# A change to a kernel

A Trainium2 kernel in Tile. Each change is traced through the code before it is run; then its result is given, and at the end why.

## The inputs

From the reference program:

~~~python
D_MODEL = 1024
BATCH = 1
SEQ = 256
DEPTH = 2
POOL_WINDOWS = (2, 4, 8, 16)
POOL_GROUPS = len(POOL_WINDOWS)
POOL_GROUP_DIM = D_MODEL // POOL_GROUPS
POOL_WIDTH = POOL_GROUPS * POOL_GROUP_DIM
ATTN_GROUPS = ((128, 1), (512, 4), (2048, 16))
HEADS_PER_GROUP = 4
N_HEADS = HEADS_PER_GROUP * len(ATTN_GROUPS)
HEAD_DIM = D_MODEL // 8
ATTN_WIDTH = N_HEADS * HEAD_DIM
ATTN_OUT = HEADS_PER_GROUP * HEAD_DIM
Q_BLOCK = 64
NEG_INF = -1e30
N_BUCKETS = 32
MAX_DISTANCE = 1024
D_FF = ((8 * D_MODEL // 3 + 255) // 256) * 256
CONV_WIDTH = 3
EPS = 1e-6
SPLITS = [int(s) for s in np.cumsum([POOL_WIDTH, ATTN_WIDTH, ATTN_WIDTH, ATTN_WIDTH, D_MODEL])]
IN_WIDTH = POOL_WIDTH + 3 * ATTN_WIDTH + 2 * D_MODEL
kernel_name = "hybrid_pool_dilated_attn_convffn_encoder"
_drawn_inputs = setup_inputs
def setup_inputs(seed: int = 0) -> dict:
    key = jax.random.key(seed)
    ks = jax.random.split(key, 16)
    f32 = jnp.float32
    def nrm(k, shape, scale):
        return jax.random.normal(k, shape, f32) * scale
    return {
        "x": nrm(ks[0], (BATCH, SEQ, D_MODEL), 1.0),
        "w_in": nrm(ks[1], (DEPTH, D_MODEL, IN_WIDTH), D_MODEL ** -0.5),
        "w_pool": nrm(ks[2], (DEPTH, POOL_GROUPS, POOL_GROUP_DIM, POOL_GROUP_DIM), POOL_GROUP_DIM ** -0.5),
        "pool_scale": 1.0 + nrm(ks[3], (DEPTH, POOL_WIDTH), 0.02),
        "w_a": nrm(ks[4], (DEPTH, POOL_WIDTH, D_MODEL), POOL_WIDTH ** -0.5),
        "w_b": nrm(ks[5], (DEPTH, ATTN_OUT, D_MODEL), ATTN_OUT ** -0.5),
        "w_o": nrm(ks[6], (DEPTH, D_MODEL, D_MODEL), D_MODEL ** -0.5),
        "norm1": 1.0 + nrm(ks[7], (DEPTH, D_MODEL), 0.02),
        "norm2": 1.0 + nrm(ks[8], (DEPTH, D_MODEL), 0.02),
        "w_up": nrm(ks[9], (DEPTH, D_MODEL, 2 * D_FF), D_MODEL ** -0.5),
        "conv_w": nrm(ks[10], (DEPTH, CONV_WIDTH, D_FF), CONV_WIDTH ** -0.5),
        "conv_b": nrm(ks[11], (DEPTH, D_FF), 0.01),
        "w_down": nrm(ks[12], (DEPTH, D_FF, D_MODEL), D_FF ** -0.5),
        "rel_bias": nrm(ks[13], (N_BUCKETS, N_HEADS), 0.2),
        "norm_f": 1.0 + nrm(ks[14], (D_MODEL,), 0.02),
    }
def setup_inputs(seed=0):
    import zlib
    import numpy as np
    out = dict(_drawn_inputs(seed))
    spreads = {}
    factors = {'pool_scale': 4.464,
     'norm1': 3.899,
     'norm2': 2.82,
     'conv_b': 8.0,
     'rel_bias': 3.55,
     'norm_f': 2.887}
    for name, (base, spread) in spreads.items():
        noise = np.random.default_rng([zlib.crc32(name.encode()), seed]).standard_normal(out[name].shape)
        drawn = base * np.exp(spread * noise) if base else spread * noise
        out[name] = __import__('jax').numpy.asarray(drawn.astype(out[name].dtype))
    for name, factor in factors.items():
        out[name] = (out[name] * factor).astype(out[name].dtype)
    return out
~~~

## The kernel

This version passes the check below. Parts that the changes do not touch are left out, as marked.

~~~python
from contextlib import ExitStack
import numpy as np
import concourse.bass as bass
import concourse.tile as tile
from concourse import mybir
from concourse._compat import with_exitstack
from concourse.masks import make_identity
F32 = mybir.dt.float32
F32R = mybir.dt.float32r
AF = mybir.ActivationFunctionType
ALU = mybir.AluOpType
AX = mybir.AxisListType
P = 128
D = 1024
S = 256
DEPTH = 2
KD = D // P
HD = 128
HPG = 4
NG = 3
NH = HPG * NG
AW = NH * HD
DFF = 2816
NF = DFF // P
EPS = 1e-6
NEG = -(2.0**100)
WINDOWS = (2, 4, 8, 16)
PAD = 8
C_Q, C_K, C_V, C_GP, C_GA = 1024, 1024 + AW, 1024 + 2 * AW, 1024 + 3 * AW, 2048 + 3 * AW
NT = 5
WARM = (5, 1)
PAIRS = (0, 1)
TABLE = (3, 4, 5, 14)
POOLED = {15: 0, 17: 1, 19: 2, 21: 3}
ORDER = "a0 g0 v0 a1 g1 a2 g2 a3 g3 a4 g4 r5 d0 d1 d2 d3 d4"
RING = 16
TWOS = (16, 20, 24, 28, 32, 36, 39, 43, 47, 51, 55)
VISITS = {
    "score": ((1, 2), (3, 4), (5, 6), (7, 8)), "expo": (3, 5, 8, 10), "norm": (4, 6, 9, 11),
    "turn": (5, 7, 10, 12), "parts": (13, 14, 19, 20), "weigh": (15, 16, 20, 21),
}
HALVES = (slice(0, 512), slice(512, D))
SEGMENTS = (HALVES, (slice(0, 512), slice(512, 768), slice(768, D)))
def _buckets(rel):
    n = -rel
    ret = (n < 0).astype(np.int32) * 16
    n = np.abs(n)
    large = 8 + (np.log(np.maximum(n, 1) / 8) / np.log(1024 / 8) * 8).astype(np.int32)
    large = np.minimum(large, 15)
    return (ret + np.where(n < 8, n, large)).astype(np.int32)
# ... lines 51 to 63 left out
def _edge_table():
    rows = []
    for w in WINDOWS:
        h = w // 2
        left = [w / (i + h) for i in range(h)]
        right = [w / (S - i + h) for i in range(S - h + 1, S)]
        rows.append(left + right + [1.0] * (16 - w + 1))
    return np.asarray(rows, np.float32).reshape(1, 64)
def moving(w, cc):
    c, c0 = divmod(cc.start, 512)
    n = cc.stop - cc.start
    w = w[:, c * 512 : c * 512 + 512].rearrange("p (a b) -> p b a", a=2)
    return w[:, c0 // 2 : (c0 + n) // 2, :]
def home(a, cc):
    c, c0 = divmod(cc.start, 512)
    n = cc.stop - cc.start
    a = a[:, c * 512 : c * 512 + 512].rearrange("p (a b) -> p a b", a=2)
    return a[:, :, c0 // 2 : (c0 + n) // 2]
def halves_of(a):
    return a.rearrange("p (a b) -> p a b", a=2)
def sorted_out(ps):
    return ps.rearrange("p (b a) -> p a b", a=2)
class Weights:
    RAW, BUFS, LOOK = 3, 5, 3
    def __init__(self, tc, pool, idle):
        self.tc, self.nc, self.pool, self.idle = tc, tc.nc, pool, idle
        self.loads, self.pieces = [], []
        self.n_loaded, self.n_split, self.n_got = 0, 0, 0
        self.raw, self.split = {}, {}
        self.live = set()
        self.behind, self.n_behind = (), 0
        self.n_scaled, self.gains = 0, None
        self.due = 0
    def add(self, src, shape, cuts, tag=None):
        n = len(self.loads)
        self.loads.append((src, shape, tag))
        return [(n, cut, c_shape) for cut, c_shape in cuts]
    def use(self, pieces, slots=()):
        slots = list(slots) + [None] * len(pieces)
        self.pieces += [p + (slot,) for p, slot in zip(pieces, slots)]
    def load(self, upto):
        while self.n_loaded < min(upto, len(self.loads)):
            src, shape, tag = self.loads[self.n_loaded]
            name = f"raw{self.n_loaded}"
            if tag is None:
                t = self.pool.tile([P, *shape], F32, tag="raw", bufs=self.RAW, name=name)
            else:
                t = self.idle.tile([P, *shape], F32, tag=tag, name=name)
# ... lines 112 to 116 left out
    def load_by(self, n):
        src, shape, tag = self.loads[self.n_loaded]
        name = f"raw{self.n_loaded}"
        if tag is None:
            t = self.pool.tile([P, *shape], F32, tag="raw", bufs=self.RAW, name=name)
        else:
            t = self.idle.tile([P, *shape], F32, tag=tag, name=name)
        self.raw[self.n_loaded] = t
# ... lines 125 to 129 left out
    def reach(self, n):
        free = self.RAW
        while n < len(self.loads):
            free -= self.loads[n][2] is None
            n += 1
            if not free:
                break
        while n < len(self.loads) and self.loads[n][2] is not None:
            n += 1
        return n
    def queue_behind(self, insts, n):
        self.behind, self.n_behind = insts, self.n_split + n
    def _split(self, upto):
# ... lines 143 to 145 left out
        while self.n_split < len(self.pieces):
# ... lines 147 to 152 left out
            self.load(n + 1)
            with ExitStack() as queued:
                if i < self.n_behind:
                    for inst in self.behind:
                        queued.enter_context(self.tc.issue_after(inst.ins))
                for part in self.open_next():
                    for make in part:
                        make()
            self.due = max(self.due, self.reach(n))
    def open_next(self):
        nc, i = self.nc, self.n_split
        n, cut, shape, slot = self.pieces[i]
        if slot is None:
            self.live.add(i)
            h, l = (
                self.pool.tile([P, *shape], F32R, tag=tag, bufs=self.BUFS, name=f"{tag}{i}")
                for tag in ("wh", "wl")
            )
        else:
            tag, part, of = (*slot, 0, 1)[:3]
            if part == 0:
                self.shared = self.idle.tile([P, of, 2, *shape], F32R, tag=tag, name=f"{tag}{i}")
# ... lines 175 to 183 left out
        def scaled(j):
            k = i // 2 * shape[0] + j
            g = self.gains[:, k : k + 1]
            return (
                lambda: nc.scalar.activation(h[:, j], src[:, j], AF.Copy, scale=g),
                lambda: nc.vector.scalar_tensor_tensor(
                    out=l[:, j], in0=src[:, j], scalar=g, in1=h[:, j].bitcast(F32),
                    op0=ALU.mult, op1=ALU.subtract,
                ),
            )
        return [scaled(j) for j in range(shape[0])]
    def get(self, look=LOOK):
        i = self.n_got
        self.n_got += 1
        self._split(i + 1 + look)
        return i, self.split[i]
    def ahead(self, n):
        self._split(self.n_got + n)
    def free(self, i):
        self.live.discard(i)
@with_exitstack
def encoder(ctx, tc, x, w_in, w_pool, pool_scale, w_a, w_b, w_o, norm1, norm2, w_up, conv_w,
            conv_b, w_down, rel_bias, norm_f, onehot, edges, out):
    nc = tc.nc
    const = ctx.enter_context(tc.tile_pool(name="const", bufs=1))
    wpool = ctx.enter_context(tc.tile_pool(name="weights", bufs=1))
    big = ctx.enter_context(tc.tile_pool(name="big", bufs=1))
    sm = ctx.enter_context(tc.tile_pool(name="small", bufs=2))
    acc = ctx.enter_context(tc.tile_pool(name="acc", bufs=4, space=bass.MemoryType.PSUM))
    mmp = ctx.enter_context(tc.tile_pool(name="mmp", bufs=4, space=bass.MemoryType.PSUM))
    dram = ctx.enter_context(tc.tile_pool(name="dram", bufs=1, space=bass.MemoryType.DRAM))
    W = Weights(tc, wpool, big)
    def cols(w, c0):
        src = w[:, c0 : c0 + 256].rearrange("(k p) c -> p k c", p=P)
        return W.add(
            src, (8, 256), [((lambda t, j=j: t[:, :, j * P : (j + 1) * P]), (8, P)) for j in (0, 1)]
        )
    def rows(w, r0, n=2, c0=0, width=1024, tag=None, pieces=2):
        src = w[r0 : r0 + n * P, c0 : c0 + width].rearrange("(k p) c -> p k c", p=P)
        h = n // pieces
        return W.add(
            src, (n, width), [((lambda t, j=j: t[:, j * h : (j + 1) * h, :]), (h, width)) for j in range(pieces)],
            tag,
        )
# ... lines 228 to 241 left out
        def half_of(w, c0, half, n):
            for j in range(n):
                W.use(rows(w, j * 512, 4, c0 + half.start, 512))
# ... lines 245 to 271 left out
        slots = (("v1",), ("ybig",), ("at2",))
# ... lines 273 to 297 left out
    h = const.tile([P, 2, D], F32, name="h")
    xv = x[0].rearrange("(m t) d -> m t d", t=2)
    def gain(src):
        g = sm.tile([P, 2 * D], F32, tag="gain", bufs=1, name="gain")[:, 0:D]
        nc.sync.dma_start(out=g, in_=src.partition_broadcast(P))
        return g
    ident = const.tile([P, P], F32, name="ident")
    mhalf = const.tile([P, 1], F32, name="mhalf")
    gcol = const.tile([P, KD], F32, name="gcol")
    def begin():
        loads = [W.load_by(n) for n in (4, 4, 2, 2)]
        def part_of_x(t, c):
            nc.sync.dma_start(out=h[:, t, c], in_=xv[:, t, c])
        first, second, others = slice(0, 256), slice(256, 512), slice(512, D)
        rows8 = sm.tile([KD, P], F32, tag="gain", bufs=1, name="grows")
# ... lines 313 to 327 left out
        ones = sm.tile([P, P], F32, tag="s", name="ones")
        nc.vector.memset(ones, 1.0)
        nc.scalar.copy(out=sm.tile([P, 1], F32, tag="rz", name="table"), in_=ones[:, 0:1])
        make_identity(nc, ident)
        nc.vector.memset(mhalf, -0.5)
        ps = mmp.tile([P, P], F32, tag="mm", name="gain_ps")
# ... lines 334 to 336 left out
        ps = mmp.tile([P, P], F32, tag="mm", name="warm_ps")
        return lambda: warm(ps, ones, WARM[1])
    def warm(ps, a, n):
        for _ in range(n):
            nc.tensor.matmul(ps, a, a, start=True, stop=True)
    prm = const.tile([P, DEPTH, 96], F32, name="prm")
    hps = const.tile([P, DEPTH, 8], F32, name="hps")
    edge = const.tile([P, 4, 16], F32, name="edge")
    def load_params():
        nc.sync.dma_start(out=edge.rearrange("p a b -> p (a b)"), in_=edges[0].partition_broadcast(P))
        for l in range(DEPTH):
            rowst = sm.tile([96, P], F32, tag="s", name="prow")
            nc.sync.dma_start(out=rowst[0:66, :], in_=conv_w[l].rearrange("w (f p) -> (w f) p", p=P))
            nc.sync.dma_start(out=rowst[66:88, :], in_=conv_b[l].rearrange("(f p) -> f p", p=P))
            nc.sync.dma_start(out=rowst[88:96, :], in_=pool_scale[l].rearrange("(f p) -> f p", p=P))
            pt = mmp.tile([P, 512], F32, tag="mm", name="prm_ps")
            nc.tensor.transpose(pt[:, :96], rowst, ident[:96, :96])
            nc.vector.tensor_copy(prm[:, l, :], pt[:, :96])
            nc.vector.tensor_scalar_mul(hps[:, l, :], prm[:, l, 88:96], 0.5)
    bt = const.tile([P, HPG, NT * P], F32, name="bt")
    def load_bias():
        oh = big.tile([P, NT * 256], F32, tag="ybig", name="onehot_sb")
        nc.gpsimd.memset(oh, 0.0)
        rb = sm.tile([P, P], F32, tag="s", name="rb")
# ... lines 361 to 369 left out
        rr = big.tile([P, P], F32R, tag="xn", name="rr")
# ... lines 371 to 374 left out
        ohr = [
            big.tile([P, n], F32R, tag=tag, name="onehot_r") for tag, n in (("q0", 1024), ("k0", 256))
# ... lines 377 to 380 left out
    def build_bias(rr, ohr):
        fsb = big.tile([96, NT * 256], F32, tag="q1", name="fsb")
        for c0, groups in ((0, (0, 0)), (512, (0, 1)), (1024, (2,))):
            width = 256 * len(groups)
            ps = acc.tile([P, 512], F32, tag="acc", name="f_ps")
# ... lines 386 to 393 left out
        fd = dram.tile([1, HPG * NT * 256], F32, name="fd")
        fv = fd[0].rearrange("(h e) -> h e", h=HPG)
        for g, cc in enumerate((slice(0, 768), slice(768, 1024), slice(1024, 1280))):
# ... lines 397 to 403 left out
    def bias_of(t, hh):
        b = bt[:, hh, P - 1 :] if t else bt[:, hh, 2 * P - 1 :]
        (pstep, pn), _ = b.ap
        return bass.AP(b.tensor, b.offset, [[pstep, pn], [(2, 3)[t] * P, 2], [P, 2], [-1, P]])
    class Norm:
        def __init__(self, fin, ahead=None):
            self.fin, self.ahead = fin, ahead
            self.xn = big.tile([P, 2, D], F32, tag="xn", name="xn")
            self.ss = [sm.tile([P, 4], F32, tag="ss", name="ss") for _ in range(2)]
        def add(self, t, n, cc, ps, whole=False):
            ss, mine, ps = self.ss[t], home(h[:, t], cc), sorted_out(ps)
            junk = halves_of(sm.tile([P, 512], F32, tag="s", name="junk")[:, 0 : cc.stop - cc.start])
# ... lines 416 to 425 left out
            if cc.stop == D:
                r = sm.tile([P, 1], F32, tag="rstd", name="rstd")
# ... lines 428 to 430 left out
    def to_channels(x2, psum, g):
        tag = "acc" if psum is acc else "mm"
        def fin(t, r, xn):
# ... lines 434 to 439 left out
            for n in range(2):
                pt = psum.tile([P, 4, P], F32, tag=tag, name="xt_ps")
# ... lines 442 to 455 left out
    def store(t, r, xn):
        ov = out[0].rearrange("(m t) d -> m t d", t=2)
        b = slice(736, D)
        for c in (slice(0, 192), slice(192, 736)):
            nc.vector.tensor_scalar_mul(xn[:, c], xn[:, c], r[:, 0:1])
            nc.sync.dma_start(out=ov[:, t, c], in_=xn[:, c])
        nc.scalar.mul(out=xn[:, b], in_=xn[:, b], mul=r[:, 0:1])
        nc.scalar.dma_start(out=ov[:, t, b], in_=xn[:, b])
        yield
    later = []
    def flush():
        while later:
            later.pop(0)()
    def chunk_mm(ps, wh, wl, xh, xl, nk):
        xh, xl = (a.rearrange("p k t m -> p k m t") for a in (xh, xl))
        for k in range(nk):
            nc.tensor.matmul(ps, wh(k), xh[:, k], start=(k == 0), stop=False)
            nc.tensor.matmul(ps, wh(k), xl[:, k], start=False, stop=False)
            nc.tensor.matmul(ps, wl(k), xh[:, k], start=False, stop=(k == nk - 1))
        return ps.rearrange("p (m t) -> p t m", t=2)
    def proj(x2):
        i, (wh, wl) = W.get()
        flush()
        ps = mmp.tile([P, S], F32, tag="mm", name="proj_ps")
        sums = chunk_mm(ps, lambda k: wh[:, k, :], lambda k: wl[:, k, :], x2[:, :, 0], x2[:, :, 1], KD)
        W.free(i)
        return sums
    def row_mm(ps, ah, al, wh, wl, first, last):
        nc.tensor.matmul(ps, ah, wh, start=first, stop=False)
        nc.tensor.matmul(ps, ah, wl, start=False, stop=False)
        nc.tensor.matmul(ps, al, wh, start=False, stop=last)
    def residual_mm(parts, n, done, hold=4, fill=None, ahead=0, seeded=False):
        ps = [[acc.tile([P, 512], F32, tag="acc", name="res_ps") for _ in range(2)] for _ in range(2)]
        def one(part, ps_, t, cc, start, stop):
            ah, al, wh, wl = part
            row_mm(ps_, ah[:, t], al[:, t], moving(wh[:, 0], cc), moving(wl[:, 0], cc), start, stop)
        held = []
# ... lines 493 to 507 left out
        if seeded:
            one_r = sm.tile([P, P], F32R, tag="u", name="one_r")
            nc.scalar.copy(out=one_r, in_=ident)
        for t in range(2):
# ... lines 512 to 514 left out
            for m, cc in enumerate(segments):
                c, c0 = divmod(cc.start, 512)
                res = ps[t][c][:, c0 : c0 + cc.stop - cc.start]
                if c0:
# ... lines 519 to 521 left out
                    res = mmp.tile([P, cc.stop - cc.start], F32, tag="mm", name="res2_ps")
# ... lines 523 to 537 left out
                if t and seeded and m == 0:
                    rest = home(h[:, t], slice(768, D))
                    hi, lo = seed = [sm.tile([P, 2, P], F32R, tag="us", name="seed") for _ in range(2)]
                    nc.vector.tensor_add(out=rest, in0=sorted_out(ps[t][1][:, 256:]), in1=rest)
                    nc.scalar.copy(out=hi, in_=rest)
                    nc.vector.tensor_sub(out=lo, in0=rest, in1=hi.bitcast(F32))
# ... lines 544 to 553 left out
    def run(gen):
        for _ in gen:
            pass
    def keep_order(engines=("PE", "Activation", "DVE")):
        traced = nc.cur_bb.bb.instructions
        first = traced[-1]
        yield
        start = next(k for k in reversed(range(len(traced))) if traced[k] is first) + 1
        before = {}
        for i in traced[start:]:
            e = i.engine.name
            if e in engines:
                if e in before:
                    info = mybir.DependencyInfo(mybir.DependencyClass.NoSync, mybir.DependencyReason.DATA)
                    tc.add_manual_dep(i, before[e].name, info, reason="source order")
                before[e] = i
    def v_tile():
        return acc.tile([P, 512], F32, tag="acc", name="v_ps")
    def v_sum(ps, x2, t, n, piece, of=4):
        _, (wh, wl) = piece
        passes = [(0, wh, 0), (0, wl, 0), (1, wh, 0), (0, wh, 1), (0, wl, 1), (1, wh, 1)]
        for m, (part, w, j) in enumerate(passes):
            nc.tensor.matmul(
                ps, x2[:, 2 * n + j, part, t, :], moving(w[:, j], HALVES[0]), start=(n + m == 0),
                stop=(n == of - 1 and m == 5),
            )
    def by_rows(x2, of, visit=None, look=W.LOOK):
        ps = [mmp.tile([P, 512], F32, tag="mm", name="rows_ps") for _ in range(2)]
        for n in range(of):
            piece = W.get(look)
            flush()
            for t in range(2):
                v_sum(ps[t], x2, t, n, piece, of)
            W.free(piece[0])
            if visit:
                visit()
        return ps
    crossed = []
    def cross(out, in_, after=0):
        for _ in range(after):
            yield
        for i in range(4):
            for j in range(4):
                a, b = slice(32 * i, 32 * i + 32), slice(32 * j, 32 * j + 32)
                crossed[:] = [nc.gpsimd.dma_start(out=out[b, i], in_=in_[a, j])]
            yield
    def blocks_in_order(a):
        return a.rearrange("p (i r t) -> p t i r", i=4, t=2)
    def turn_rows(out, ps):
        for t in range(2):
            nc.vector.transpose(
                out=out[:, :, t].rearrange("p j (a c) r -> p a c j r", a=2),
                in_=ps[t].rearrange("p (c j r a) -> p a c j r", a=2, c=2, j=4),
            )
    def blocks(out, in_):
        for i in range(4):
            for j in range(4):
                a, b = slice(32 * i, 32 * i + 32), slice(32 * j, 32 * j + 32)
                nc.vector.transpose(out=out[b, :, :, a], in_=in_[a, :, :, b])
                yield
    def two_parts(tag, name):
        return big.tile([P, KD, 2, 2, P], F32R, tag=tag, name=name)
    def values_of_x(keep_values):
        wait = begin()
        W.gains = gcol
        raw_x = [
            big.tile([P, KD, 2, P], F32R, tag=tag, name=name) for tag, name in (("xn", "xuh"), ("q1", "xul"))
        ]
        xuh, xul = raw_x
        ss = [sm.tile([P, 4], F32, tag="ss", name="ss") for _ in range(2)]
        rs = [sm.tile([P, 1], F32, tag="rstd", name="rstd") for _ in range(2)]
        def turn_x(t, c0, n=4):
            pt = mmp.tile([P, n, P], F32, tag="mm", name="xt_ps")
            for k in range(n):
                nc.tensor.transpose(pt[:, k, :], h[:, t, (c0 + k) * P : (c0 + k + 1) * P], ident)
            hi, lo = (a[:, c0 : c0 + n, t, :] for a in (xuh, xul))
            def rest():
                nc.vector.tensor_sub(out=lo, in0=pt, in1=hi.bitcast(F32))
            def keep(engine=nc.scalar.copy):
                engine(out=hi, in_=pt)
                return rest
            def copy(f):
                nc.scalar.copy(out=f[:, c0 % 4 : c0 % 4 + n, t, :], in_=pt)
            return keep, copy
        def square(t, n):
            cc = HALVES[n]
            junk = sm.tile([P, 512], F32, tag="s", name="junk")
# ... lines 641 to 644 left out
            else:
                nc.vector.scalar_tensor_tensor(
                    out=junk, in0=h[:, t, cc], scalar=1.0 / D, in1=h[:, t, cc],
                    op0=ALU.mult, op1=ALU.mult, accum_out=ss[t][:, n : n + 1],
                )
            if n == 0:
# ... lines 651 to 655 left out
        ps = [[v_tile() for _ in range(2)] for _ in range(2)]
        chunks, pieces = {}, {}
        def split(k, g):
            if k % 2 == 0:
                pieces[k, g] = W.n_split
                chunks[k, g], chunks[k + 1, g] = W.open_next()
            hi, lo = chunks[k, g]
            hi()
            return lo
        def both(k, g):
            return split(k, g)()
        def product(k, g, t, kind):
            wh, wl = W.split[pieces[k // 2 * 2, g]]
            a, w = {"hh": (xuh, wh), "lh": (xul, wh), "hl": (xuh, wl)}[kind]
            return nc.tensor.matmul(
                ps[g][t], a[:, k, t, :], moving(w[:, k % 2], HALVES[0]), start=k == 0 and kind == "hh",
                stop=k == KD - 1 and kind == "hl",
            )
        def products(k, g):
            for t in range(2):
                for kind in ("hh", "lh", "hl"):
                    last = product(k, g, t, kind)
            return last
        def normalised(k, rows, f):
            f = f[:, k % 4 : k % 4 + 2]
            for j in range(2):
                nc.vector.scalar_tensor_tensor(
                    out=f[:, j], in0=f[:, j], scalar=gcol[:, k + j : k + j + 1], in1=rows,
                    op0=ALU.mult, op1=ALU.mult,
                )
            oh, ol = (x2[:, k : k + 2, part] for part in (0, 1))
            nc.scalar.copy(out=oh, in_=f)
            return lambda: nc.vector.tensor_sub(out=ol, in0=f, in1=oh.bitcast(F32))
        fs = [big.tile([P, 4, 2, P], F32, tag=tag, name="xu") for tag in ("q0", "k0")]
        keep0, copy0 = turn_x(0, 0, 2)
        wait()
        keep1, copy1 = turn_x(1, 0, 2)
        rest = keep0(nc.vector.tensor_copy)
        low = split(0, 0)
        rest()
        rest = keep1()
        low()
        product(0, 0, 0, "hh")
        product(0, 0, 0, "lh")
        product(0, 0, 1, "hh")
        product(0, 0, 0, "hl")
        product(0, 0, 1, "hl")
        rest()
        product(0, 0, 1, "lh")
        both(0, 1)
        copy0(fs[0])
        both(1, 0)
        copy1(fs[0])
        products(0, 1)
        both(1, 1)
        for t in range(2):
            product(1, 0, t, "hh")
            product(1, 0, t, "lh")
        for t in range(2):
            product(1, 0, t, "hl")
        turns = turn_x(0, 2, 2), turn_x(1, 2, 2)
        for t, (keep, copy) in enumerate(turns):
            rest = keep()
            copy(fs[0])
            rest()
            both(2, t)
        products(1, 1)
        for g in range(2):
            products(2, g)
            both(3, g)
        for t in range(2):
            for n in range(2):
                pool = square(t, n)
        turns = [turn_x(t, 4) for t in range(2)]
        for t, (keep, copy) in enumerate(turns):
            rest = keep()
            rest()
            both(4, t)
            products(3, t)
        for g in range(2):
            products(4, g)
            both(5, g)
            turns[g][1](fs[1])
        W.load(6)
        for g in range(2):
            both(6, g)
        rows = mmp.tile([P, 2, P], F32, tag="mm", name="r_ps")
# ... lines 743 to 745 left out
        def ahead():
            (hi, lo), = W.open_next()
            hi()
            return lo
        rest = normalised(0, rows, fs[0])
        for low in lows:
            last = low()
        for g in range(2):
            products(5, g)
        W.load(7)
        W.n_got = W.n_split
# ... lines 757 to 762 left out
        for g in range(2):
            products(6, g)
        low = ahead()
        more()
# ... lines 767 to 770 left out
        for g in range(2):
            products(7, g)
        more()
        for t in range(2):
            for g in range(2):
                keep_values(t, g, ps[g][t], rs)
        W.behind = (pool, last)
        return x2
    for l in range(DEPTH):
        vh = big.tile([P, 2, 512], F32R, tag="v0", name="vh")
        vl = big.tile([P, 2, 512], F32R, tag="gates", name="vl")
        v = big.tile([P, 2, 2 * 512], F32, tag="v1", name="v")
        def keep_values(t, g, ps, r=None):
            out = halves_of(v[:, t, (g - 1) * 512 : g * 512] if g else vh[:, t])
            ps, low = sorted_out(ps), halves_of(vl[:, t])
            if r is None:
                nc.scalar.copy(out=out, in_=ps)
                if g == 0:
                    nc.vector.tensor_sub(out=low, in0=ps, in1=out.bitcast(F32))
            else:
                nc.scalar.mul(out=out, in_=ps, mul=r[t][:, 0:1])
                if g == 0:
                    nc.vector.scalar_tensor_tensor(
                        out=low, in0=ps, scalar=r[t][:, 0:1], in1=out.bitcast(F32),
                        op0=ALU.mult, op1=ALU.subtract,
                    )
        if l == 0:
            with tc.manual_schedule():
                x2 = values_of_x(keep_values)
        else:
# ... lines 801 to 812 left out
        if l == 0:
            load_params()
            with tc.issue_after(W.behind[1].ins):
                bias = build_bias(*load_bias())
        plh = big.tile([P, KD, 2, P], F32R, tag="ybig", name="plh")
        pll = big.tile([P, KD, 2, P], F32R, tag="at2", name="pll")
        pooled = {}
        def pool(gi):
            w = WINDOWS[gi]
            n, c = divmod(2 * gi, 4)
            u = sm.tile([P, 2, S + 2 * PAD], F32, tag="u", name="u")
            nc.vector.memset(u[:, :, 0:PAD], 0.0)
            nc.vector.memset(u[:, :, PAD + S :], 0.0)
            for j in range(2):
                nc.scalar.copy(out=blocks_in_order(u[:, j, PAD : PAD + S]), in_=u2[:, n, c + j])
            yield
            cur, n = u, S + 2 * PAD
            sh = 1
            while sh < w:
                nxt = sm.tile([P, 2, S + 2 * PAD], F32, tag="us", name="us")
                n -= sh
                nc.vector.tensor_add(
                    out=nxt[:, :, 0:n], in0=cur[:, :, 0:n], in1=cur[:, :, sh : sh + n]
                )
                cur = nxt
                sh *= 2
            yield
            hw = w // 2
            o = PAD - hw
            e = edge[:, gi, 0:hw].unsqueeze(1).to_broadcast([P, 2, hw])
            nc.vector.tensor_mul(out=cur[:, :, o : o + hw], in0=cur[:, :, o : o + hw], in1=e)
            if hw > 1:
                e = edge[:, gi, hw : w - 1].unsqueeze(1).to_broadcast([P, 2, hw - 1])
                r = slice(o + S - hw + 1, o + S)
                nc.vector.tensor_mul(out=cur[:, :, r], in0=cur[:, :, r], in1=e)
            pd = sm.tile([P, 2, S], F32, tag="us", name="pd")
            nc.vector.scalar_tensor_tensor(
                out=pd, in0=cur[:, :, o : o + S], scalar=1.0 / w, in1=u[:, :, PAD : PAD + S],
                op0=ALU.mult, op1=ALU.subtract,
            )
            ph, pl = plh[:, 2 * gi : 2 * gi + 2], pll[:, 2 * gi : 2 * gi + 2]
            yield
            pd = pd.rearrange("p k (m t) -> p k t m", t=2)
            nc.scalar.copy(out=ph, in_=pd)
            nc.vector.tensor_sub(out=pl, in0=pd, in1=ph.bitcast(F32))
            pooled[gi] = (ph, pl)
            yield
        def two_sets(rows, turned, visit, each=False):
            for n in range(2):
                ps = by_rows(x2, 4, visit)
                def evict(n=n, ps=ps):
                    turn_rows(rows[:, :, n], ps)
                    if each:
                        crossing.append(cross(turned[:, :, n], rows[:, :, n]))
                    elif n:
                        crossing.append(cross(turned, rows))
                later.append(evict)
            return turned.rearrange("p i n t c r -> p n c t i r")
        def pair(tag, name, pool=big, **more):
            return pool.tile([P, 4, 2, 2, 4, 32], F32, tag=tag, name=name, **more)
        count, crossing, pooling = 0, [], []
        def early():
            nonlocal count
            count += 1
            if l == 0 and count in TABLE:
                next(bias)
            if crossing and next(crossing[0], "end") == "end":
                crossing.pop(0)
            if count in POOLED:
                pooling.append(pool(POOLED[count]))
            for one in pooling:
                next(one, None)
        ordered = keep_order()
        if l:
            next(ordered)
        both = big.tile([P, 2, 4, 2, 2, 4, 32], F32, tag="m2", name="u2")
        u2 = two_sets(both[:, 0], both[:, 1], early)
        if l == 0:
            next(ordered)
        qk1 = two_sets(pair("xn", "qk1_rows"), pair("q1", "qk1"), early)
        qk2 = two_sets(pair("gain", "qk2_rows", sm, bufs=1), pair("k1", "qk2"), early)
        def pool_out(po2):
            for j in range(2):
                i, (wh, wl) = W.get()
                for gg in range(2):
                    ph, pl = pooled[2 * j + gg]
                    for oc in range(2):
                        ps = acc.tile([P, S], F32, tag="acc", name="pool_ps")
# ... lines 901 to 905 left out
                        def evict(c=c, ps=ps):
                            sc = hps[:, l, c : c + 1]
                            nc.scalar.activation(po2[:, c, 0], ps, AF.Copy, scale=sc)
                            nc.vector.scalar_tensor_tensor(
                                out=po2[:, c, 1], in0=ps, scalar=sc, in1=po2[:, c, 0].bitcast(F32),
                                op0=ALU.mult, op1=ALU.subtract,
                            )
                        later.append(evict)
                    if gg:
                        W.free(i)
                    yield
        qh = big.tile([P, HPG, 2, P], F32R, tag="q0", name="qh")
        kh = big.tile([P, HPG, 2, P], F32R, tag="k0", name="kh")
        probs, sums, ptiles, split = {}, {}, {}, {}
        def score(hh, t):
            if t == 0:
                probs[hh] = sm.tile([P, 2, 512], F32, tag="s", name="probs")
                sums[hh] = [sm.tile([P, 2], F32, tag=tag, name=tag) for tag in ("nm", "z", "rz")]
            ps = acc.tile([P, 512], F32, tag="acc", name="s_ps")
# ... lines 925 to 934 left out
            def evict():
                s = probs[hh][:, t]
                nc.vector.tensor_add(
                    out=s.rearrange("p (a b c) -> p a b c", a=2, b=2),
                    in0=ps.rearrange("p (a c b) -> p a b c", a=2, b=2), in1=bias_of(t, hh),
                )
                nc.vector.tensor_reduce(
                    out=sums[hh][0][:, t : t + 1], in_=s, axis=AX.X, op=ALU.max, negate=True
                )
            later.append(evict)
        def expo(hh):
            nm, z, _ = sums[hh]
            for t in range(2):
                p, one = probs[hh][:, t], slice(t, t + 1)
                nc.scalar.activation(p, p, AF.Exp, bias=nm[:, one], accum_out=z[:, one])
        def norm(hh):
            _, z, rz = sums[hh]
            nc.vector.reciprocal(rz, z)
            for t in range(2):
                p = probs[hh][:, t]
                nc.vector.tensor_scalar(
                    out=p, in0=p, scalar1=rz[:, t : t + 1], scalar2=0.5, op0=ALU.mult, op1=ALU.mult
                )
        def turn(hh):
            pair, e = divmod(hh, 2)
            if e == 0:
                if pair:
                    rows = big.tile([P, 4, 2, 2, 4, 32], F32, tag="k1", name="rows")
                else:
                    rows = sm.tile([P, 4, 2, 2, 4, 32], F32, tag="gain", bufs=1, name="rows")
                pt = big.tile([P, 4, 2, 2, 4, 32], F32, tag=("ybig", "xn")[pair], name="pt")
# ... lines 966 to 971 left out
            if e:
                crossing.append(cross(pt, rows))
        def parts(hh):
            pair, e = divmod(hh, 2)
            pt = ptiles[pair][1][:, :, e].rearrange("p i t c r -> p c t i r")
            pth = sm.tile([P, 2, 2, P], F32R, tag="us", name="pth")
            ptl = sm.tile([P, 2, 2, P], F32R, tag="us", name="ptl")
            for c in range(2):
                hi, lo = (a[:, c].rearrange("p t (i r) -> p t i r", i=4) for a in (pth, ptl))
                nc.scalar.copy(out=hi, in_=pt[:, c])
                def rest(lo=lo, hi=hi, c=c):
                    nc.vector.tensor_sub(out=lo, in0=pt[:, c], in1=hi.bitcast(F32))
                later.append(rest)
            split[hh] = pth, ptl, pt[:, 2:4]
        def weigh(hh):
            pth, ptl, pt = split.pop(hh)
            ps = acc.tile([P, S], F32, tag="acc", name="o_ps")
# ... lines 989 to 1002 left out
            if not at2:
                at2.append(big.tile([P, HPG, 2, 2, P], F32R, tag="at2", name="at2"))
            oh, ol = at2[0][:, hh, 0], at2[0][:, hh, 1]
            def evict():
                nc.scalar.copy(out=oh, in_=places)
                nc.vector.tensor_sub(out=ol, in0=places, in1=oh.bitcast(F32))
            later.append(evict)
        visits = [[] for _ in range(24)]
        for f in (expo, norm, parts, weigh, turn):
            for hh, visit in enumerate(VISITS[f.__name__]):
                visits[visit].append((f, hh))
        for hh, at in enumerate(VISITS["score"]):
            for t, visit in enumerate(at):
                visits[visit].append((score, hh, t))
        keys = []
        def scaled_queries():
            q = big.tile([P, HPG, 2, P], F32, tag="at2", name="q")
            free = qk1.rearrange("p n c t i r -> p i n t c r")[:, :, 0].rearrange("p h t c r -> p h t (c r)")
            for qk, a in ((qk1, q), (qk2, free)):
                keys.append((a, qk[:, 1]))
                for hh in range(HPG):
                    o = a[:, hh].rearrange("p t (i r) -> p t i r", i=4)
                    nc.scalar.mul(out=o, in_=qk[:, 0, hh], mul=HD**-0.5)
                    yield
        at2 = []
        def step():
            if crossing and next(crossing[0], "end") == "end":
                crossing.pop(0)
            for f, *at in visits.pop(0):
                f(*at)
        qkl = big.tile([P, 2, HPG, 2, P], F32R, tag="xn", name="qkl")
# ... lines 1034 to 1037 left out
        for c in PAIRS:
            for n in range(4):
# ... lines 1040 to 1045 left out
                def evict(hi=hi, lo=lo, hd=hd, scale=scale, src=src):
                    nc.scalar.mul(out=hi[:, hd], in_=src, mul=scale)
                    nc.vector.scalar_tensor_tensor(
                        out=lo[:, hd], in0=src, scalar=scale, in1=hi[:, hd].bitcast(F32),
                        op0=ALU.mult, op1=ALU.subtract,
                    )
                later.append(evict)
                if 4 * c + n < 6:
                    early()
# ... lines 1055 to 1060 left out
        ps = by_rows(x2, 4, step)
        def keep(ps=ps):
            for t in range(2):
                keep_values(t, 2, ps[t])
        later.append(keep)
        pa = []
        def tanh_of(cc, ps):
            if not pa:
                pa.append(big.tile([P, 2, D], F32, tag="q1", name="pa"))
            for t in range(2):
                nc.scalar.activation(halves_of(pa[0][:, t, cc]), sorted_out(ps[t]), AF.Tanh, scale=0.5)
        for n, cc in enumerate(HALVES):
            ps = by_rows(x2, 4, step)
            later.append(lambda cc=cc, ps=ps: tanh_of(cc, ps))
        def merged(n, cc, visit):
            th = {}
            def by_branch(ps):
                for t in range(2):
                    p = halves_of(pa[0][:, t, cc])
                    nc.vector.scalar_tensor_tensor(
                        out=p, in0=p, scalar=1.0, in1=sorted_out(ps[t]), op0=ALU.add, op1=ALU.mult
                    )
            def gates(ps):
                th[0] = big.tile([P, 2, 512], F32, tag=("q0", "k0")[n], name="th")
                for t in range(2):
                    nc.scalar.activation(halves_of(th[0][:, t]), sorted_out(ps[t]), AF.Tanh, scale=0.5)
            def together(ps):
                for t in range(2):
                    p = halves_of(th[0][:, t])
                    nc.vector.scalar_tensor_tensor(
                        out=p, in0=p, scalar=1.0, in1=sorted_out(ps[t]), op0=ALU.add, op1=ALU.mult
                    )
                    nc.vector.tensor_add(out=p, in0=p, in1=halves_of(pa[0][:, t, cc]))
            for a, of, what in ((po2, 4, by_branch), (x2, 4, gates), (at2, 2, together)):
                if a is x2 and n:
                    two = big.tile([P, 2, KD, 2, P], F32R, tag="m2", name="m2")
                    m2.extend((two[:, 0], two[:, 1]))
                ps = by_rows(a[0] if a is at2 else a, of, visit)
                later.append(lambda what=what, ps=ps: what(ps))
            return th
        def keep_merged(c0, t, m):
            hi, lo = (a[:, c0 : c0 + 4, t] for a in m2)
            if len(m.ap) == 4:
                hi, lo = (a.rearrange("p c (i r) -> p c i r", i=4) for a in (hi, lo))
            nc.scalar.copy(out=hi, in_=m)
            nc.vector.tensor_sub(out=lo, in0=m, in1=hi.bitcast(F32))
        m2 = []
        th = merged(0, HALVES[0], step)
        assert not any(visits) and not crossing
        next(ordered, None)
        g2 = gain(norm2[l])
        way = big.tile([P, 2, 4, 2, 4, 32], F32, tag="k1", name="way")
        def turn_half(th=th):
            nc.vector.transpose(
                out=way[:, 0].rearrange("p j t c r -> p (t c) j r"),
                in_=th[0].rearrange("p t (c j r) -> p (t c) j r", c=4, j=4),
            )
        later.append(turn_half)
        def first_half():
            yield from cross(way[:, 1], way[:, 0])
            for _ in range(2):
                yield
            for t in range(2):
                yield
                keep_merged(0, t, way[:, 1, :, t].rearrange("p i c r -> p c i r"))
        first = first_half()
        th = merged(1, HALVES[1], lambda: next(first, None))
        x2 = two_parts("x", "x2")
        norm = Norm(to_channels(x2, acc, g2))
        entry = []
        def begin_mlp():
            ps, held = v_tile(), [W.get() for _ in range(4)]
            for n in range(3):
                v_sum(ps, x2, 0, n, held[n])
            entry.extend((held, ps))
            return lambda: v_sum(ps, x2, 0, 3, held[3])
        out_mm = residual_mm(lambda k: (m2[0][:, k], m2[1][:, k]), KD, norm.add, fill=begin_mlp)
        next(out_mm)
        way = big.tile([P, 2, 4, 4, 32], F32, tag="k1", name="way2")
        nc.vector.transpose(
            out=way[:, 0].rearrange("p j c r -> p c j r"),
            in_=th[0][:, 1].rearrange("p (c j r) -> p c j r", c=4, j=4),
        )
        through = dram.tile([P, 4, P], F32, name=f"through{l}")
# ... lines 1145 to 1150 left out
        pt = mmp.tile([P, 4, P], F32, tag="mm", name="mt_ps")
        for k in range(4):
            nc.tensor.transpose(pt[:, k, :], th[0][:, 0, k * P : (k + 1) * P], ident)
        keep_merged(4, 0, pt)
        for _ in range(4):
# ... lines 1156 to 1159 left out
        acth, actl = (
            [
                big.tile([P, n, 2, P], F32R, tag=tag, name=f"act{tag}")
# ... lines 1163 to 1168 left out
        def turn_up(kind, n, ps):
            if kind != "g":
                pair[:] = (
                    big.tile([P, 4, 2, 2, 4, 32], F32, tag=tags[n % 2], name=name)
# ... lines 1173 to 1177 left out
            if kind == "g":
                crossing.append(cross(pair[1], pair[0]))
            if kind == "r":
                crossing.append(cross(out, rows, 1))
        def rows_of(f):
            n, c = divmod(f, 4)
            return (turned["r", n][:, j + c] if n == 5 else turned[k, n][:, c] for k, j in (("a", 0), ("g", 2)))
        def two_up(f):
            a = sm.tile([P, 2, S], F32, tag="u", name="a")
            yg = sm.tile([P, 4, S], F32, tag="s", name="yg")
            for j in range(2):
# ... lines 1189 to 1193 left out
                nc.vector.scalar_tensor_tensor(
                    out=y[:, 1:], in0=aj[:, : S - 1], scalar=w0, in1=y[:, 1:], op0=ALU.mult, op1=ALU.add
                )
                nc.vector.scalar_tensor_tensor(
                    out=y[:, : S - 1], in0=aj[:, 1:], scalar=w2, in1=y[:, : S - 1],
                    op0=ALU.mult, op1=ALU.add,
                )
            yield
            c = float(np.sqrt(2.0 / np.pi))
            y, g = yg[:, 0:2], yg[:, 2:4]
            y2 = sm.tile([P, 2, S], F32, tag="us", name="y2")
            nc.scalar.activation(y2, y, AF.Square, scale=float(np.sqrt(0.044715)))
            nc.vector.scalar_tensor_tensor(
                out=y2, in0=y2, scalar=1.0, in1=y, op0=ALU.add, op1=ALU.mult
            )
            yield
            nc.scalar.activation(y2, y2, AF.Tanh, scale=c)
            nc.vector.scalar_tensor_tensor(
                out=y2, in0=y2, scalar=1.0, in1=y, op0=ALU.add, op1=ALU.mult
            )
            for j in range(2):
# ... lines 1215 to 1224 left out
            nc.vector.scalar_tensor_tensor(
                out=al, in0=g, scalar=0.5, in1=ah.bitcast(F32), op0=ALU.mult, op1=ALU.subtract
            )
            for j in range(2):
# ... lines 1229 to 1232 left out
        def begin_values():
            ps, held = v_tile(), late["pieces"] + [W.get() for _ in range(2)]
            for n in range(3):
                v_sum(ps, x2, 0, n, held[n])
            begun.extend((held, ps))
            return lambda: v_sum(ps, x2, 0, 3, held[3])
        down = residual_mm(
            lambda k: acts[k], NF, lambda *a: late["norm"].add(*a),
            fill=begin_values if l + 1 < DEPTH else None, ahead=3, seeded=l + 1 == DEPTH,
        )
        count, twos, open_two = 0, [], []
        def unit():
            nonlocal count
            count += 1
            if crossing and next(crossing[0], "end") == "end":
                crossing.pop(0)
            if count in TWOS:
                open_two.append(two_up(2 * len(twos)))
                twos.append(count)
            for two in open_two:
                next(two, None)
# ... lines 1254 to 1286 left out
_INS = ['x', 'w_in', 'w_pool', 'pool_scale', 'w_a', 'w_b', 'w_o', 'norm1', 'norm2', 'w_up', 'conv_w',
        'conv_b', 'w_down', 'rel_bias', 'norm_f']
_OUTS = [((1, S, D), 'float32')]
def kernel(**inputs):
# ... lines 1291 to 1297 left out
    for name, a in given.items():
        arrays[f"in_{name}_dram"] = a
        args.append(
            nc.dram_tensor(f"in_{name}_dram", a.shape, mybir.dt.from_np(a.dtype), kind="ExternalInput").ap()
        )
    for i, (shape, dtype) in enumerate(_OUTS):
        dt = mybir.dt.from_np(np.dtype(dtype))
        args.append(nc.dram_tensor(f"out_{i}_dram", shape, dt, kind="ExternalOutput").ap())
# ... lines 1306 to 1311 left out
~~~

## The check

Each version is built for the chip and then run in the instruction-level simulator with its race detector on. The run must end, and the outputs must be finite and agree with the reference within bounds. A version can fail by a data race, a semaphore race, a deadlock, NaN or inf, wrong values, a read of memory that it has not written, or a refusal by the build. The simulator fills memory that was never written with NaN and refuses most reads of bytes that still belong to an earlier tile. Tile gives a tile its slot at its first write; tiles of one tag take their slots in the order in which the code first writes them, while other ready work may be reordered; a deadlock over slots is found when the kernel is built. The race detector takes semaphore waits and drains, with what follows from them, as order. Queue order serves between TensorE's matmuls and transposes, except in the row-tile case below; on another engine it does not order a compute instruction's write after an earlier compute instruction's read, whatever the distance. It also counts as data races, when nothing orders them, two engines on one PSUM bank and 32-partition quadrant, reads included; two matmuls from different row tiles of one tiling mode into one bank and quadrant; and two Pool instructions in which different Q7 cores both read or both write the same 16 partitions, the cores being counted from each operand's start partition. A wait on an engine's compute instruction covers its earlier compute instructions. Most reads of SBUF or PSUM bytes last written under another tensor's name are refused, padding included.

## Change 1, to the kernel above

~~~diff
--- before.py
+++ after.py
@@ -31,7 +31,7 @@
 WARM = (5, 1)
 PAIRS = (0, 1)
 TABLE = (3, 4, 5, 14)
-POOLED = {15: 0, 17: 1, 19: 2, 21: 3}
+POOLED = {16: 0, 17: 1, 19: 2, 21: 3}, {15: 0, 17: 1, 19: 2, 21: 3}
 ORDER = "a0 g0 v0 a1 g1 a2 g2 a3 g3 a4 g4 r5 d0 d1 d2 d3 d4"
 RING = 16
 TWOS = (16, 20, 24, 28, 32, 36, 39, 43, 47, 51, 55)
@@ -708,12 +708,9 @@
         copy1(fs[0])
         products(0, 1)
         both(1, 1)
-        for t in range(2):
-            product(1, 0, t, "hh")
-            product(1, 0, t, "lh")
-        for t in range(2):
-            product(1, 0, t, "hl")
-        turns = turn_x(0, 2, 2), turn_x(1, 2, 2)
+        turn = turn_x(0, 2, 2)
+        products(1, 0)
+        turns = turn, turn_x(1, 2, 2)
         for t, (keep, copy) in enumerate(turns):
             rest = keep()
             copy(fs[0])
@@ -878,8 +875,8 @@
                 next(bias)
             if crossing and next(crossing[0], "end") == "end":
                 crossing.pop(0)
-            if count in POOLED:
-                pooling.append(pool(POOLED[count]))
+            if count in POOLED[l]:
+                pooling.append(pool(POOLED[l][count]))
             for one in pooling:
                 next(one, None)
         ordered = keep_order()
@@ -1085,12 +1082,15 @@
                 for t in range(2):
                     nc.scalar.activation(halves_of(th[0][:, t]), sorted_out(ps[t]), AF.Tanh, scale=0.5)
             def together(ps):
-                for t in range(2):
-                    p = halves_of(th[0][:, t])
-                    nc.vector.scalar_tensor_tensor(
-                        out=p, in0=p, scalar=1.0, in1=sorted_out(ps[t]), op0=ALU.add, op1=ALU.mult
-                    )
-                    nc.vector.tensor_add(out=p, in0=p, in1=halves_of(pa[0][:, t, cc]))
+                with ExitStack() as one_by_one:
+                    for t in range(2):
+                        p = halves_of(th[0][:, t])
+                        nc.vector.scalar_tensor_tensor(
+                            out=p, in0=p, scalar=1.0, in1=sorted_out(ps[t]), op0=ALU.add, op1=ALU.mult
+                        )
+                        last = nc.vector.tensor_add(out=p, in0=p, in1=halves_of(pa[0][:, t, cc]))
+                        if n:
+                            one_by_one.enter_context(tc.issue_after(last.ins))
             for a, of, what in ((po2, 4, by_branch), (x2, 4, gates), (at2, 2, together)):
                 if a is x2 and n:
                     two = big.tile([P, 2, KD, 2, P], F32R, tag="m2", name="m2")
~~~

### Trace

1. Hunks in order.
- Hunk 1: `POOLED` becomes a pair of tables indexed by layer; layer 0 starts `pool(0)` at count 16, layer 1 stays at 15.
- Hunk 2: in `values_of_x`, `turn_x(0, 2, 2)` moves ahead of the chunk-1, group-0 products, which become `products(1, 0)`. Touches `mmp` tag "mm", `acc` tiles `ps[0][t]`, TensorE order.
- Hunk 3: `early` reads `POOLED[l]`. Touches the issue order of `sm` tags "u" and "us" (bufs=2) and `plh`, `pll`.
- Hunk 4: `together` adds, for n = 1, NoSync edges on VectorE from the t = 1 instructions to the t = 0 `tensor_add`.

2. Hunk 2, accumulation flags. `products(1, 0)` issues t0 hh, lh, hl, then t1 hh, lh, hl: the same six matmuls as the removed loops. `start=k == 0 and kind == "hh"` and `stop=k == KD - 1 and kind == "hl"` are both false at k = 1. `ps[0][0]` and `ps[0][1]` are separate `acc` tiles of [128, 512] fp32, a 2 KiB bank each. Within each tile the order hh, lh, hl is as before, so the sums are bit-identical.

3. Hunk 2, operands of the products. They read `xuh[:, 1, t]`, `xul[:, 1, t]` and `w[:, 1]` of `pieces[0, 0]`. The x parts come from `keep0`/`keep1` and their `rest()` (c0 = 0, n = 2, chunks 0 and 1); the weight half comes from `both(1, 0)`. All of these are traced above the hunk. The removed block held only matmuls, whose waits are data waits that reappear on the same instructions.

4. Hunk 2, the moved transposes. They read `h[:, 0, 256:512]` and `ident`, loaded in `begin()` (the load lines are left out). Both writes are traced before the old and the new position alike, and neither depends on TensorE products: `part_of_x` is a plain DMA from `xv`. At worst TensorE stalls on the DMA.

5. Hunk 2, PSUM slots under `manual_schedule`. Can the moved tile wait for an "mm" slot whose release needs a later TensorE instruction? Tiles in printed order: `gain_ps`, `warm_ps`, xt(0,0), xt(1,0), then xt(0,2) as fifth and xt(1,2) as sixth, with 4 slots. The relative order of first writes is unchanged. At the new position: xt(0,0) has its last readers `keep0`, `rest`, `copy0`; xt(1,0) has `keep1`, `rest`, `copy1`; `warm_ps` is finished by `wait()`. All are traced before `both(1, 1)`. No "mm" accessor lies in the six products that were jumped, since they write `acc`. So the set of free slots at the new position equals that at the old one. The readers of the freed tiles on ScalarE and VectorE wait only on earlier TensorE work.

6. Hunk 2, bank conflicts. xt(0,2) is written by TensorE into an "mm" bank while the products write `acc` banks; all use full 128-row operands, so row tiles do not differ. Its readers `keep()`, `copy(fs[0])`, `rest()` stay in the loop below, with Tile's same-bank ordering of two engines within the tile. No new pair shares a bank.

7. Hunk 3, counts. `two_sets` calls `by_rows(x2, 4, visit)` twice: 8 counts each. `u2` gives 1..8, `qk1` 9..16, `qk2` 17..24. The `PAIRS` loop adds one for each `4 * c + n < 6`: 25..30 by the printed lines. The cross of `u2` is appended by the evict of n = 1, flushed at the first piece of `qk1`, before count 9; it steps at 9, 10, 11, 12 and ends at 13. So all of `u2` is traced before count 15 or 16, and the later start reads written data.

8. Length of `pool`. Four yields: step 1 writes `u`; step 2 writes the `us` chain; step 3 writes `pd`; step 4 writes `ph`, `pl` and frees `pd`. `u` is last read in step 3. Old layer 0: pool 0 at 15..18. New: pool 0 at 16..19, pool 1 at 17..20, pool 2 at 19..22, pool 3 at 21..24. All end by 24, before `pool_out` and before the "ybig" and "at2" tags are reused. Layer 1 is untouched.

9. Tag "u", two slots. u0 lives 16..18, u1 17..19, u2 starts at 19. At count 19, `for one in pooling` runs pool 0, pool 1 step 3, then pool 2 step 1. u0 was released at 18, so u2 has a slot.

10. Tag "us", two slots, old order. Count 16: A (w = 2, one `nxt`). Count 17: pd0, frees A. Count 18: pool 0 step 4 frees pd0; then pool 1 (w = 4) writes B1, then B2 reading B1. Two live at most. Count 19: pd1 reads B2. The list order, pool 0 before pool 1, is what frees pd0 in time; the same stagger of two counts serves pools 2 and 3.

11. Tag "us", new order in layer 0. Count 17: pool 0 step 2 writes A; pool 1 step 1 writes u1. Count 18: pool 0 step 3 writes pd0, reading A, which is then released. Pool 1 step 2: `sh = 1` writes B1 into A's slot. `sh = 2` writes B2 with `in0=cur`, which is B1, so B1 stays live. pd0 holds the other slot until `nc.scalar.copy(out=ph, in_=pd)` and `nc.vector.tensor_sub(out=pl, in0=pd, ...)`, now traced at count 19, after B2. Three tiles of a two-slot tag are live in source order.

12. Can the scheduler move pd0's readers ahead of B2? Slot order alone permits it: those readers write `plh` and `pll`, not "us" tiles. The question is `keep_order`. For layer 0, `if l == 0: next(ordered)` runs straight after `u2`, at count 8, and the generator closes at `next(ordered, None)` after `merged(0, ...)`. Counts 18 and 19 lie inside. It chains every DVE instruction behind its predecessor with `add_manual_dep(i, before[e].name, ...)`. So `tensor_sub(out=pl, in0=pd0)` must follow the B2 `tensor_add` on VectorE.

13. The cycle. The B2 add needs a slot. B1's slot is released only after the B2 add itself reads it. pd0's slot is released only after the `tensor_sub`, which is chained behind the B2 add. `u` and `us` are different tags, so no third slot exists; `sm` has `bufs=2` and the `us`/`pd` calls do not override it. B2 can never be placed. This depends on no timing, and such a cycle is found at build.

14. Hunk 4, briefly. For n = 1 the t = 1 `scalar_tensor_tensor` and `tensor_add` queue behind the t = 0 add, an earlier instruction in source order. `merged(1, ...)` lies outside `keep_order`; the edges point backwards only and form no cycle. The context entered after t = 1 encloses nothing. Operands and values are unchanged.

15. Weighing. Hunks 2 and 4 close on steps 5 and 14. Hunks 1 and 3 together cut the stagger between pool 0 and pool 1 from two counts to one in layer 0, which puts pd0, B1 and B2 live together in two "us" slots with VectorE held to source order. The forecast is a slot deadlock reported while the kernel is built, ahead of any simulation.

Verdict before the run: it deadlocks (chance of passing: 6 in 100).

### Result

The version deadlocked.

~~~text
DeadlockException: Deadlock detected!
Tile raw19_882 (needed by I-883, InstDMACopy from kernel.py::114) is waiting for a slot of tag 'raw' of pool 'weights' (bufs=3); all of that tag's slots are held by raw16_718, raw17_761, raw18_819.
Tile us_817 (needed by I-818, InstTensorTensor from kernel.py::831) is waiting for a slot of tag 'us' (without tag= or offset=, a tile's tag is its name) of pool 'small' (bufs=2); all of that tag's slots are held by pd_813, us_815.
If the tiles on a line above must be live at the same time, raise bufs= for their tag or give some of them another tag.
  line 1306, in kernel: with tile.TileContext(nc) as tc:
~~~

## Trying a fix

Steps 11 to 13 found this: `us_817` is B2, and `pd_813` and `us_815` are pd0 and B1, filling `bufs=2`; `raw19_882` likely waits downstream. One of the three needs other storage; `u`, last read by pd's own instruction, can hold pd and keeps the new counts.

~~~diff
--- before.py
+++ after.py
@@ -843,5 +843,5 @@
                 r = slice(o + S - hw + 1, o + S)
                 nc.vector.tensor_mul(out=cur[:, :, r], in0=cur[:, :, r], in1=e)
-            pd = sm.tile([P, 2, S], F32, tag="us", name="pd")
+            pd = u[:, :, PAD : PAD + S]
             nc.vector.scalar_tensor_tensor(
                 out=pd, in0=cur[:, :, o : o + S], scalar=1.0 / w, in1=u[:, :, PAD : PAD + S],
~~~

With pd in `u`, tag "us" holds only the running pair of sums. The write goes element for element over `in1`, after every shifted read of `u`. Each `u` now lives one count longer, but pool 0 ends at 19 before pool 2 takes its slot, and pool 1 ends at 20 before pool 3 at 21; layer 1 has more room. Remaining risk: a second fault in the moved transposes or the new edges, hidden by the deadlock. Chance of passing: 88 in 100.

The patched version passed the check.

The run confirms that the patched version builds and passes; it was not run on a chip. The patch cures the fault: `pd` takes no "us" slot, and the start at count 16 stays. It gives up room in tag "u", whose tiles are held one count longer. "layer 1 has more room" holds for pool 0 only: pool 1 still ends at 20. A separate tag for `pd` is another place, if SBUF has room. "One of the three needs other storage" is too strong: without the `yield` between the write of `pd` and its two readers, both readers would be traced before the adds of pool 1. Neither alternative was run.

## Why change 1 failed

The rule that decides the case is that tiles of a tag that must be live together cannot exceed `bufs`; it comes from the message, and the chain that closes the cycle comes from `keep_order` in the code. Before the change, the start at 15 put step 4 of pool 0 ahead of the adds of pool 1 in list order, so the readers of `pd` came first and at most two tiles were live.

On a chip. The build stops while the instructions are being ordered, so no program exists and nothing reaches a chip.

The trace in hindsight. Steps 11 to 13 decided it, and step 12 supplied the `keep_order` chain that closes the cycle. Steps 4 and 5 rested partly on left-out lines of `begin`, step 7 on left-out lines of the `PAIRS` loop, and step 8 on the unprinted call of `pool_out`. The patched version keeps every hunk of the change, and it passes the check with the moved `turn_x` and the `issue_after` edges in place, as steps 2 to 6 and 14 expected. The trace did not foresee the line on tag "raw"; the patch leaves that tag alone and the version builds, so that wait needed no cure of its own.

To carry over. When a change moves the start count of one of several interleaved generators that share a pool tag, list count by count, and in list order within a count, the tiles of that tag that are live and compare the number with `bufs`. Where `keep_order` holds an engine to source order, check that each reader of a held tile on that engine is traced before that engine's write that needs the slot, and that no reader on another engine waits on that write.
